# A change to a kernel

A Trainium2 kernel in raw Bass. Each change is traced through the code before it is run; then its result is given, and at the end why.

## The inputs

From the reference program:

~~~python
D_MODEL = 1024
BATCH = 1
SEQ = 512
DEPTH = 1
N_META = 16
ATTN_HEADS = 4
ATTN_HEAD_DIM = 64
ATTN_VALUE_DIM = 2 * ATTN_HEAD_DIM
ATTN_WIDTH = ATTN_HEADS * ATTN_VALUE_DIM
CONV_WIDTH = D_MODEL - ATTN_WIDTH
CONV_K = 3
MIX_WIDTH = ATTN_WIDTH + CONV_WIDTH
IN_PROJ_WIDTH = 3 * ATTN_WIDTH + 3 * CONV_WIDTH
N_EXPERTS = 16
EC_CAPACITY_FACTOR = 2
D_FF_EXPERT = 2 * D_MODEL
ROPE_THETA = 10000.0
Q_BLOCK = 128
NORM_EPS = 1e-6
DEPTH_2 = 2
CHUNK = 64
N_MEM = 256
N_A_LAYERS = DEPTH_2 // 2
N_B_LAYERS = DEPTH_2 - N_A_LAYERS
EPS = 1e-6
M_HEADS = 4
M_HEAD_DIM = D_MODEL // M_HEADS
M_WIDTH = M_HEADS * M_HEAD_DIM
CONV_W = 4
B_HEADS = 8
QK_NOPE = 128
QK_ROPE = 64
QK_HEAD = QK_NOPE + QK_ROPE
V_HEAD = 128
B_WIDTH = B_HEADS * V_HEAD
Q_LORA = 384
KV_LORA = 256
MEM_HEADS = 4
MEM_HEAD_DIM = 128
MEM_WIDTH = MEM_HEADS * MEM_HEAD_DIM
A_IN = 2 * M_WIDTH + 3 * M_WIDTH + 2 * M_HEADS + 2 * MEM_WIDTH
B_IN = Q_LORA + B_WIDTH + 2 * MEM_WIDTH
A_MIX = M_WIDTH + MEM_WIDTH
def setup_inputs(seed=0):
    out = dict(first_inputs(seed))
    for name, value in second_inputs(seed + 1).items():
        if name != "x":
            out[name + "_2"] = value
    return out
def setup_inputs(seed=0):
    import zlib
    import numpy as np
    out = dict(_drawn_inputs(seed))
    spreads = {}
    factors = {'lambda_q1': 8.0,
     'attn_subln_g': 4.578,
     'ffn_norm_g': 4.658,
     'a_norm_2': 6.581,
     'a_conv_b_2': 64.0,
     'a_ig_bias_2': 200.0,
     'a_h_norm_2': 8.0,
     'b_norm_2': 8.0,
     'b_q_lat_norm_2': 8.0,
     'b_q_gain_2': 8.0,
     'kv_norm_2': 8.0,
     'kv_lat_norm_2': 8.0,
     'k_gain_2': 8.0,
     'mem_norm_2': 8.0,
     'mem_q_gain_2': 8.0,
     'mem_k_gain_2': 8.0}
    for name, (base, spread) in spreads.items():
        noise = np.random.default_rng([zlib.crc32(name.encode()), seed]).standard_normal(out[name].shape)
        drawn = base * np.exp(spread * noise) if base else spread * noise
        out[name] = __import__('jax').numpy.asarray(drawn.astype(out[name].dtype))
    for name, factor in factors.items():
        out[name] = (out[name] * factor).astype(out[name].dtype)
    return out
~~~

## The kernel

This version passes the check below. Parts that the changes do not touch are left out, as marked.

~~~python
from contextlib import ExitStack
import numpy as np
import concourse.bass as bass
from concourse import mybir
F32 = mybir.dt.float32
F32R = mybir.dt.float32r
U32 = mybir.dt.uint32
ALU = mybir.AluOpType
ACT = mybir.ActivationFunctionType
AX = mybir.AxisListType
P = 128
D = 1024
KD = D // P
META = 16
SEQ = 512
L1 = META + SEQ
TILES1 = [(i * P, min(P, L1 - i * P)) for i in range(-(-L1 // P))]
TILES2 = [(i * P, P) for i in range(SEQ // P)]
HALF1 = L1 // 2
EPS = 1e-6
LAM_INIT = 0.2
AH, AV = 4, 128
NE = 16
CAP = 2 * L1 // NE
FF = 2 * D
FH = FF // 2
ROUNDS = -(-CAP // 8)
MEM = 256
MH, MDH = 4, 256
MW = MH * MDH
MEMH, MEMD = 4, 128
BH = 8
NOPE, ROPE = 128, 64
QKH = NOPE + ROPE
QL, KVL = 384, 256
NEG = -1.0e30
SLOT = 2048
NSLOT = 12
NPIECE, NSPLIT = 6, 3
MIXING = ([(5120, 8), (5128, 256), (5384, 256), (5640, 256), (5896, 256)] + [(256 * i, 256) for i in range(12)]
          + [(start + 256 * i, 256) for i in range(4) for start in (4096, 3072)])
TWO_PI = 2.0 * np.pi
PI_A = 6.28125
PI_B = float(np.float32(np.round((TWO_PI - PI_A) * 2 ** 19) / 2 ** 19))
PI_C = float(np.float32(TWO_PI - PI_A - PI_B))
ROUND = 12582912.0
def fixed_tables():
    i = np.arange(P)
    ident = np.eye(P)
    rot = np.zeros((P, P))
    for m in range(P):
        if m % 64 < 32:
            rot[m + 32, m] = -1.0
        else:
            rot[m - 32, m] = 1.0
    upto = (i[:, None] <= i[None, :])
    ones = np.ones((P, P))
    after = (i[:, None] > i[None, :])
    causal = np.where(i[None, :] > i[:, None], NEG, 0.0)
    chunk = np.where(i[None, :] // 64 > i[:, None] // 64, NEG, 0.0)
    freq = (np.float32(10000.0) ** (-np.arange(0, 64, 2, dtype=np.float32) / np.float32(64))).astype(np.float32)
    freqs = np.broadcast_to(freq[None, :], (P, 32))
# ... lines 63 to 69 stand in the diff
    def __init__(self, sem):
        self.sem, self.count = sem, 0
    def on(self, engine):
        def step(ins):
            self.count += 1
            ins.then_inc(self.sem, 1)
            engine.wait_ge(self.sem, self.count)
        return step
class Machine:
    def __init__(self, nc, ctx, dram):
        self.nc, self.ctx, self.dram = nc, ctx, dram
        self.stage, self.stage_sems, self.cooling, self.cleared = 0, [], [], []
        self.ps = ctx.enter_context(nc.psum_tensor("ps", [P, 8, 512], F32))
        self.ring_at = 16640
        self.keep_at = self.ring_at + NSLOT * SLOT * 4
        self.keep_end = self.keep_at
        self.ring = self.at("ring", [P, NSLOT, SLOT], self.ring_at)
        self.low_ring = self.ring_at + 6 * SLOT * 4
        self.pieces = self.at("pieces", [P, NPIECE, SLOT], self.low_ring)
        self.high = self.at("pieces_high", [P, NSPLIT, SLOT], self.ring_at, F32R)
        self.low_part = self.at("pieces_low", [P, NSPLIT, SLOT], self.ring_at + NSPLIT * SLOT * 4, F32R)
        self.gaps = [self.ring_at + 3 * SLOT * 4 * i + 2 * SLOT * 4 for i in range(2)]
        self.masks = self.keep("masks", [P, 7 * P + 32])
        self.ident = self.masks[:, 0:P]
        self.rot = self.masks[:, P:2 * P]
        self.upto = self.masks[:, 2 * P:3 * P]
        self.after = self.masks[:, 3 * P:4 * P]
        self.causal = self.masks[:, 4 * P:5 * P]
        self.chunk = self.masks[:, 5 * P:6 * P]
        self.ones = self.masks[:, 6 * P:7 * P]
        self.freqs = self.masks[:, 7 * P:7 * P + 32]
        self.cols = self.keep("cols", [P, 2, P])
        self.eps = self.keep("eps", [P, 1])
        self.lam = self.keep("lam", [P, 1])
        self.gpe = self.keep("gpe", [P, 2, ROPE])
        self.gate_bias = self.keep("gate_bias", [P, 2 * MH])
        self.arena = self.keep_end
        self.dve_steps = Steps(self.lasting("dve_step"))
        self.act_steps = Steps(self.lasting("act_step"))
        self.pool_steps = Steps(self.lasting("pool_step"))
        self.block_loaded = [self.lasting("block_loaded0"), self.lasting("block_loaded1")]
        self.block_free, self.first_sent = {}, {}
        self.first_loaded = self.lasting("first_loaded")
        self.sent = 0
        self.taken = 0
        self.blocks = []
        self.experts_sent = 0
        self.expert_loaded = [self.lasting(f"expert_loaded{i}") for i in range(NPIECE)]
    def lasting(self, name):
        return self.ctx.enter_context(self.nc.semaphore(name))
    def sem(self, name):
        s = self.nc.alloc_semaphore(name)
        self.stage_sems.append(s)
        return s
    def clear_early(self, sems):
        self.stage_sems = [s for s in self.stage_sems if all(s is not x for x in sems)]
        for s in sems:
            self.nc.gpsimd.sem_clear(s)
# ... lines 128 to 133 left out
        self.cooling, self.cleared, self.stage_sems = self.cleared + self.stage_sems, [], []
        self.stage += 1
    def at(self, name, shape, offset, dt=F32):
        return self.nc.alloc_sbuf_tensor_at(name, shape, dt, offset=offset)
    def keep(self, name, shape, dt=F32):
        t = self.at(name, shape, self.keep_end, dt)
        size = 4 * int(np.prod(shape[1:]))
        self.keep_end += -(-size // 32) * 32
        return t
    def area(self, name, shape, offset, dt=F32):
        assert self.arena + offset + 4 * int(np.prod(shape[1:])) <= 229344, name
        return self.at(name, shape, self.arena + offset, dt)
    def low(self, name, shape, offset):
        assert offset + 4 * int(np.prod(shape[1:])) <= 6 * SLOT * 4
# ... lines 148 to 208 left out
        self.count = self.done = self.place = self.before = None
class SplitGemm:
    def __init__(self, m, name, jobs, slots, banks=8, bank_order=None, bank_waits=None):
# ... lines 212 to 222 left out
        count, n_ready, ring, last_in = {"act": 0, "dve": 0}, 0, 0, {}
        for j, job in enumerate(jobs):
            _, k, cols = self.block(j)
            n_units = self.main_units(j)
            self.first_unit.append(len(self.units))
# ... lines 228 to 233 left out
            for unit in new:
# ... lines 235 to 247 left out
                self.units.append(unit)
# ... lines 249 to 307 left out
    def products(self, pe, after=None, start=0, stop=None):
# ... lines 309 to 362 left out
        ins = self.jobs[unit.job]["take"](None, unit.u, self.psum(unit))
# ... lines 364 to 367 left out
    def split(self, which, engine, after=None, start=0):
# ... lines 369 to 404 left out
class PairGemm(SplitGemm):
# ... lines 406 to 412 left out
    def psum(self, unit):
        pair = self.m.ps[:, 2 * unit.bank:2 * unit.bank + 2, :]
        if self.jobs[unit.job]["kind"] == "features":
            return pair[:, :, 0:HALF1]
        tiles = TILES1[2 * unit.u:2 * unit.u + 2]
        return pair[0:tiles[0][1], 0:len(tiles), 0:256]
    def multiply(self, pe, unit, w, a, first, last):
        psum, u = self.psum(unit), unit.u
        for i, (x, y) in enumerate(((0, 0), (0, 1), (1, 0))):
            for b in range(psum.shape[1]):
                if self.jobs[unit.job]["kind"] == "features":
                    lhs, rhs = w[:, x, u * P:(u + 1) * P], a[:, y, b * HALF1:(b + 1) * HALF1]
# ... lines 425 to 429 left out
class FeatureGemm:
    def __init__(self, m, name, kept, takes, pair, slots):
        self.m, self.kept, self.takes = m, kept, takes
        self.ns, self.n_steps = len(slots), 2 * len(takes)
        self.psum = m.ps[:, pair:pair + 2, 0:HALF1]
# ... lines 435 to 456 left out
    def multiply(self, pe, s):
# ... lines 458 to 462 left out
        for i in range(4):
            k = 4 * a + i
            for n, (x, y) in enumerate(((0, 0), (0, 1), (1, 0))):
                for b in range(2):
                    ins = pe.matmul(self.psum[:, b, :], w[:, x, i, :], self.kept[:, k, y, b * HALF1:(b + 1) * HALF1],
# ... lines 468 to 482 left out
def first_layer_stage(m, tok, hn, qk, v, raw, turns, rot_work, kept, slots, late_slots, mixed, names, at, start_at, scales_at,
                      out_slots, load_early, beside):
    others = len(m.stage_sems)
    nc, ps, dram = m.nc, m.ps, m.dram
    nt = len(TILES1)
    halved = lambda t: t.rearrange("p (a b) -> p a b", a=2)
    scale = 64.0 ** -0.5
    tok_junk = m.area("n1_junk", [P, D], start_at)
    stage = m.area("gain_rows", [P, 2, P], start_at + 4096)
    lq = m.area("lambda_rows", [P, 4, 64], start_at + 5120)
    lw = m.area("lambda_work", [P, 2, 64], start_at + 6144)
    ls = m.area("lambda_sums", [P, 4], start_at + 6656)
    mix_rows = m.area("mix_rows", [KD, P], start_at + 6688)
    mix_cols = m.area("mix_cols", [P, KD], start_at + 7200)
    diagonal = m.area("n1_diagonal", [P, L1], start_at + 7232)
    tok_ss = m.area("n1_ss", [P, 3, nt], start_at + 10272)
    scales = m.area("n1_scales", [P, L1], scales_at)
    n1 = {name: m.sem("n1_" + name) for name in
          "cleared first small mix_turned mix_taken squared root inverse turned evicted diagonal spread spread_taken".split()}
    wide = m.lasting("n1_wide")
    gains_turned, gains_taken = m.sem("gains_turned"), m.sem("gains_taken")
    sums, lambda_exps, lambda_ready = m.sem("lambda_sums_ready"), m.sem("lambda_exps_ready"), m.sem("lambda_ready")
    turns_loaded = m.sem("turns_loaded")
    tokens = [m.sem(f"tokens{t}_loaded") for t in range(nt)]
    came = [32] + [16] * (nt - 1)
    order = (0, 1, 2, 4, 3)
    to, m.col_of, loads = 0, {}, []
    for name, src in names:
        k = src.shape[0]
        if to < P and to + k > P:
            to = P
        m.col_of[name] = to
        loads.append((src, to // P, to % P, k))
        to += k
    assert to <= 2 * P
    n_small = 1 + len(loads)
    def take_qk(n0, scale=1.0):
        return lambda step, u, psum: nc.scalar.activation(halved(qk[:, n0 + u, :]), psum, ACT.Copy, scale=scale)
    def take_raw(n):
        return lambda psum: nc.vector.tensor_tensor(halved(raw[:, n, :]), psum, halved(scales[:]), ALU.mult)
    def take_v(c):
        def f(step, u, psum):
            if c == 0 and u == 0:
                nc.scalar.wait_ge(n1["inverse"], 1)
            for b in range(psum.shape[1]):
                rows, t = psum.shape[0], 2 * u + b
                ins = nc.scalar.activation(v[0:rows, t, 256 * c:256 * (c + 1)], psum[:, b, :], ACT.Copy,
                                           scale=tok_ss[0:rows, 2, t:t + 1])
            return ins
        return f
    takes = [("features", "act", take_qk(2 * i, scale if i < 2 else 1.0)) for i in range(4)]
    takes += [("tokens", "act", take_v(c)) for c in range(2)]
    takes += [("features", "dve", lambda step, u, psum, i=i: take_raw(i + u)(psum)) for i in (0, 4)]
    jobs = [dict(kind=kind, act=hn, engine=engine, take=take, early=True) for kind, engine, take in takes]
    jobs[0]["ready"] = {0: [(n1["evicted"], 2 * nt - 1)], 4: [(n1["evicted"], 2 * nt)]}
    for j, job in enumerate(jobs):
        job["split" if j else "keep"] = lambda k: kept[:, k]
    g = PairGemm(m, "in1", jobs, slots, banks=3)
    late = FeatureGemm(m, "late1", kept, [take_raw(i) for i in (8, 9, 2, 6, 10, 3, 7, 11)], 6, late_slots)
# ... lines 542 to 549 stand in the diff
    e = m.area("da_e", [P, 3, 2, L1], at)
    at += 24 * L1
    st = m.area("da_st", [P, 4, 8], at)
    ss = m.area("da_ss", [P, 3, len(TILES1) * AH], at + 128)
    qz = m.area("da_qz", [P, 3, 2, P], at + 384)
    junk = m.area("da_junk", [P, AV], at + 3456)
    shifted = m.area("da_conv", [P, L1], at + 3968)
    spare = m.low_ring + 64 * L1
    pt = m.at("da_pt", [P, 2, len(TILES1), P], spare)
    o = m.at("da_o", [P, len(TILES1), AH, AV], spare + 8 * len(TILES1) * P)
    s = {name: m.sem("da_" + name) for name in
         "scored maxed q_ready exped weights turned pt_ready summed o_ready squared root scaled o_turned cleared "
         "mixed_taken convolved".split()}
    nu = len(units)
    ready = {AH + c: [(s["convolved"], c + 1)] for c in range(4)}
    ready[AH].append((s["scored"], 2 * nu))
    ready[0] = [(s["mixed_taken"], nt)]
    bank_waits = {i: [(s["exped"], 2 * nu)] for i in range(4)}
    bank_waits.update({i: [(s["pt_ready"], nu)] for i in (4,)})
    bank_waits.update({i: [(s["mixed_taken"], nt)] for i in (5, 6)})
    own = m.stage_sems[others:]
    out = out_gemm(m, "out1", mixed, tok, TILES1, out_slots, ready, [4, 5, 6, 0, 1, 2, 3, 7], banks=7,
                   bank_waits=bank_waits)
    out_on_tensor, out_on_scalar, out_on_vector = beside
    o_bank = lambda t: 5 + t % 3
    rows = lambda u: TILES1[units[u][1]][1]
    pair = lambda i: slice(2 * i, 2 * i + 2)
    with nc.Block() as block:
        @block.sync
        def _(sp):
            x = dram["x"][0]
            sp.dma_start(m.masks[:, 0:P], dram["masks"][:, 0:P]).then_inc(n1["first"], 16)
            sp.dma_start(mix_rows[:], dram["mix_norm_g"][0].rearrange("(k p) -> k p", p=P)).then_inc(n1["first"], 16)
            sp.dma_start(tok[0:META, 0, :], dram["meta_tokens"]).then_inc(tokens[0], 16)
            sp.dma_start(tok[META:P, 0, :], x[0:P - META, :]).then_inc(tokens[0], 16)
            for t in order[1:]:
                t0, n = TILES1[t]
                sp.dma_start(tok[0:n, t, :], x[t0 - META:t0 - META + n, :]).then_inc(tokens[t], 16)
            m.send_blocks(sp, 1)
            sp.wait_ge(n1["cleared"], 1)
            for src, g_, to, k in loads:
                sp.dma_start(stage[to:to + k, g_, :], src).then_inc(n1["small"], 16)
            sp.dma_start(m.masks[:, P:], dram["masks"][:, P:]).then_inc(n1["small"], 16)
            sp.dma_start(turns[:], dram["turns"]).then_inc(turns_loaded, 16)
            m.send_blocks(sp, 18)
            sp.wait_ge(late.used, late.n_steps)
            load_early(sp)
            out.send(sp)
        @block.tensor
        def _(pe):
            def turn_tokens():
                pe.wait_ge(n1["first"], 32)
                pe.transpose(ps[:, 4, 0:KD], mix_rows[:], m.ident[0:KD, 0:KD]).then_inc(n1["mix_turned"], 1)
                u = 0
                for t in order:
                    n = TILES1[t][1]
                    pe.wait_ge(tokens[t], came[t])
                    for half in range(2):
                        if u >= 4:
                            pe.wait_ge(n1["evicted"], u - 3)
                        for k in range(4):
                            f = 4 * half + k
                            ins = pe.transpose(ps[:, u % 4, k * P:k * P + n], tok[0:n, t, f * P:(f + 1) * P],
                                               m.ident[0:n, 0:n])
                        ins.then_inc(n1["turned"], 1)
                        u += 1
            def spread_scales():
                pe.wait_ge(n1["small"], 16 * n_small)
                pe.wait_ge(n1["diagonal"], nt)
                for a in range(2):
                    ins = pe.matmul(ps[:, 6 + a, 0:HALF1], m.ones, diagonal[:, a * HALF1:(a + 1) * HALF1],
                                    start=True, stop=True)
                ins.then_inc(n1["spread"], 1)
            def turn_gains():
                pe.wait_ge(n1["spread_taken"], 3)
# ... lines 625 to 637 stand in the diff
                pe.wait_ge(s["q_ready"], 2 * u + 3)
                if u:
                    pe.wait_ge(s["exped"], 2 * u + i - 1)
                else:
                    pe.wait_ge(g.out["dve"], 2 + i)
                for a in range(2):
                    ins = pe.matmul(ps[0:n, 2 * i + a, 0:HALF1], qz[:, u % 3, i, 0:n],
                                    qk[:, 4 + h, a * HALF1:(a + 1) * HALF1], start=True, stop=True)
                ins.then_inc(s["scored"], 1)
            def turn(u, tiles):
                n = rows(u)
                if 0 in tiles:
                    pe.wait_ge(s["weights"], u + 1)
                    if u == 0:
                        pe.wait_ge(g.out["dve"], 4)
                elif u >= 1:
                    pe.wait_ge(s["o_ready"], u)
                for k in tiles:
                    k0, w = TILES1[k]
                    ins = pe.transpose(ps[0:w, 4 + k // 4, (k % 4) * P:(k % 4) * P + n],
                                       e[0:n, u % 3, 0, k0:k0 + w], m.ident[0:n, 0:n])
                ins.then_inc(s["turned"], 1)
            def values(u):
                h, t = units[u]
                n = TILES1[t][1]
                pe.wait_ge(s["pt_ready"], u + 1)
                for k, (k0, w) in enumerate(TILES1):
                    ins = pe.matmul(ps[0:n, 5, 0:AV], pt[0:w, u % 2, k, 0:n],
                                    v[0:w, k, h * AV:(h + 1) * AV], start=(k == 0), stop=(k == nt - 1))
# ... lines 667 to 676 stand in the diff
                if u in step_of:
                    late.multiply(pe, step_of[u])
                if u < nu:
                    scores(u, 0)
                if u >= 2:
                    turn(u - 2, range(4, 5))
                if u < nu:
                    scores(u, 1)
                if u >= 2:
                    values(u - 2)
            for i in range(len(step_of), late.n_steps):
                late.multiply(pe, i)
            def turn_o(t):
                n = TILES1[t][1]
                pe.wait_ge(s["scaled"], t + 1)
                if t == 0:
                    pe.wait_ge(s["o_ready"], nu)
                    pe.wait_ge(late.took, late.n_steps // 2)
                if t >= 3:
                    pe.wait_ge(s["mixed_taken"], t - 2)
                for h in range(AH):
                    ins = pe.transpose(ps[:, o_bank(t), h * P:h * P + n], o[0:n, t, h, :], m.ident[0:n, 0:n])
                ins.then_inc(s["o_turned"], 1)
            out.products(pe, stop=1)
            for t in range(3):
                turn_o(t)
            out.products(pe, start=1, stop=2)
            for t in range(3, nt):
                turn_o(t)
            out.products(pe, out_on_tensor(pe), start=2)
        @block.scalar
        def _(act):
            def exps(u, i):
                n = rows(u)
                b = u % 3
                act.wait_ge(s["maxed"], 2 * u + i + 1)
                if u >= 3:
                    act.wait_ge(s["turned"], 2 * (u - 2))
                nc.scalar.activation(e[0:n, b, i, :].rearrange("p (a c) -> p a c", a=2),
                                     ps[0:n, pair(i), 0:HALF1], ACT.Exp, bias=st[0:n, u % 4, i:i + 1],
                                     accum_out=st[0:n, u % 4, 2 + i:3 + i]).then_inc(s["exped"], 1)
            def take_turned(u):
                n = rows(u)
                act.wait_ge(s["turned"], 2 * u + 1)
                nc.scalar.activation(pt[:, u % 2, 0:4, 0:n],
                                     ps[:, 4, :].rearrange("p (k c) -> p k c", k=4)[:, :, 0:n], ACT.Copy)
            def take_last_turned(u):
                n, w = rows(u), TILES1[-1][1]
                act.wait_ge(s["turned"], 2 * u + 2)
                nc.scalar.activation(pt[0:w, u % 2, 4, 0:n], ps[0:w, 5, 0:n], ACT.Copy).then_inc(s["pt_ready"], 1)
            def take_values(u):
                h, t = units[u]
                n = TILES1[t][1]
                act.wait_ge(s["summed"], u + 1)
                nc.scalar.activation(o[0:n, t, h, :], ps[0:n, 5, 0:AV], ACT.Copy,
                                     scale=st[0:n, u % 4, 4:5]).then_inc(s["o_ready"], 1)
            def squares():
                act.wait_ge(n1["cleared"], 1)
                nc.scalar.activation(tok_ss[:, 1, 0:1], m.eps[:], ACT.Sqrt)
                for i, t in enumerate(order):
                    n = TILES1[t][1]
                    act.wait_ge(tokens[t], came[t])
                    nc.scalar.activation(tok_junk[0:n, :], tok[0:n, t, :], ACT.Square, scale=D ** -0.5,
                                         accum_out=tok_ss[0:n, 0, t:t + 1]).then_inc(n1["squared"], 1)
                    act.wait_ge(n1["squared"], i + 1)
            def root():
                nc.scalar.activation(tok_ss[:, 1, :], tok_ss[:, 0, :], ACT.Sqrt, bias=m.eps[:, 0:1]).then_inc(n1["root"], 1)
            def exp_lambda():
                act.wait_ge(sums, 2)
                nc.scalar.activation(ls[:, 2:4], ls[:, 0:2], ACT.Exp).then_inc(lambda_exps, 1)
            squares()
            work = {2: [root], 20: [exp_lambda]}
            for i in range(late.ns):
                work.setdefault(n_early - 2 + i, []).append(lambda i=i: late.high_of(act, i))
            g.split("act", act, work)
            for u in range(nu + 2):
                if u >= 2:
                    take_turned(u - 2)
                i = step_of.get(u)
                if u >= 2:
                    take_last_turned(u - 2)
                if u < nu:
                    exps(u, 0)
                if u >= 2:
                    take_values(u - 2)
                if u < nu:
                    exps(u, 1)
                if i is not None and i + late.ns < late.n_steps:
                    late.high_of(act, i + late.ns)
            out.highs(act, 0)
            act.wait_ge(s["squared"], nu)
            nc.scalar.activation(ss[:, 1, :], ss[:, 0, :], ACT.Sqrt, bias=m.eps[:, 0:1]).then_inc(s["root"], 1)
            out.split("act", act, out_on_scalar(act), start=1)
        @block.vector
# ... lines 771 to 782 stand in the diff
                n, b = rows(u), u % 3
                of = lambda c, w=1: st[0:n, u % 4, c:c + w]
                dve.wait_ge(s["exped"], 2 * u + 2)
                step(nc.vector.reciprocal(of(4, 2), of(2, 2)))
                step(nc.vector.scalar_tensor_tensor(out=of(6), in0=of(5), scalar=m.lam[0:n, :], in1=of(2),
                                                    op0=ALU.mult, op1=ALU.mult))
                nc.vector.scalar_tensor_tensor(out=e[0:n, b, 0, :], in0=e[0:n, b, 1, :], scalar=of(6),
                                               in1=e[0:n, b, 0, :], op0=ALU.mult,
                                               op1=ALU.add).then_inc(s["weights"], 1)
            def squares(u):
                h, t = units[u]
                n = TILES1[t][1]
                dve.wait_ge(s["o_ready"], u + 1)
                nc.vector.tensor_tensor_reduce(
                    out=junk[0:n, :], in0=o[0:n, t, h, :], in1=o[0:n, t, h, :], scale=1.0 / AV, scalar=0.0,
                    op0=ALU.mult, op1=ALU.add,
                    accum_out=ss[0:n, 0, t * AH + h:t * AH + h + 1]).then_inc(s["squared"], 1)
                dve.wait_ge(s["squared"], u + 1)
            def maxima(u):
                n = rows(u)
                for i in range(2):
                    dve.wait_ge(s["scored"], 2 * u + i + 1)
                    nc.vector.tensor_reduce(st[0:n, u % 4, i:i + 1], ps[0:n, pair(i), 0:HALF1],
                                            AX.XY, ALU.max, negate=True).then_inc(s["maxed"], 1)
            def take_tokens():
                dve.wait_ge(n1["mix_turned"], 1)
                nc.vector.tensor_copy(mix_cols[:], ps[:, 4, 0:KD]).then_inc(n1["mix_taken"], 1)
                dve.wait_ge(n1["mix_taken"], 1)
                u = 0
                for t in order:
                    t0, n = TILES1[t]
                    for half in range(2):
                        dve.wait_ge(n1["turned"], u + 1)
                        bank = ps[:, u % 4, :].rearrange("p (k c) -> p k c", k=4)[:, :, 0:n]
                        gain = spread(mix_cols[:, 4 * half:4 * half + 4], n)
                        nc.vector.tensor_tensor(hn[:, 4 * half:4 * half + 4, t0:t0 + n], bank, gain,
                                                ALU.mult).then_inc(n1["evicted"], 1)
                        u += 1
            def invert():
                dve.wait_ge(n1["root"], 1)
                nc.vector.reciprocal(tok_ss[:, 2, :], tok_ss[:, 1, :]).then_inc(n1["inverse"], 1)
                dve.wait_ge(n1["inverse"], 1)
                for t, (t0, n) in enumerate(TILES1):
                    nc.vector.tensor_scalar(diagonal[:, t0:t0 + n], m.ident[:, 0:n], tok_ss[:, 2, t:t + 1], None,
                                            ALU.mult).then_inc(n1["diagonal"], 1)
            def take_scales():
                dve.wait_ge(n1["spread"], 1)
                dve.wait_ge(turns_loaded, 16)
                spread_out = ps[:, 6:8, 0:HALF1]
                nc.vector.tensor_copy(halved(scales[:]), spread_out).then_inc(n1["spread_taken"], 1)
                for i in range(2):
                    nc.vector.tensor_tensor(halved(turns[:, i, :]), spread_out, halved(turns[:, i, :]),
                                            ALU.mult).then_inc(n1["spread_taken"], 1)
                dve.wait_ge(n1["spread_taken"], 3)
            def take_gains():
                dve.wait_ge(gains_turned, 1)
                nc.vector.tensor_copy(m.cols[:].rearrange("p a b -> p (a b)"), ps[:, 6, 0:2 * P]).then_inc(gains_taken, 1)
                dve.wait_ge(gains_taken, 1)
                step(nc.vector.tensor_scalar(m.col("subln"), m.col("subln"), 1.0 - LAM_INIT, None, ALU.mult))
# ... lines 842 to 850 left out
                step(nc.vector.tensor_scalar(m.lam[:], m.lam[:], -LAM_INIT, None, ALU.add))
                dve.sem_inc(lambda_ready, 1)
            nc.vector.memset(m.eps[:], EPS)
            nc.vector.memset(tok_ss[:], 1.0)
            nc.vector.memset(ss[:], 1.0).then_inc(s["cleared"], 1)
            nc.vector.memset(stage[:], 0.0).then_inc(n1["cleared"], 1)
            dve.wait_ge(s["cleared"], 1)
            dve.wait_ge(n1["cleared"], 1)
            take_tokens()
            after = {3: [invert], 8: [take_scales], 11: [take_gains], 18: [sum_lambda], 24: [take_lambda]}
            for n in range(8):
                after.setdefault(turn_at[n] + 3, []).append(lambda n=n: turn(n))
            for i in range(late.ns):
                after.setdefault(n_early - 2 + i, []).append(lambda i=i: late.low_of(dve, i))
            g.split("dve", dve, after)
            for u in range(nu + 4):
                if 1 <= u <= nu:
                    combine(u - 1)
                i = step_of.get(u)
                if i is not None and i % 2:
                    late.take(dve, i // 2)
                if u < nu:
                    maxima(u)
                if u >= 4:
                    squares(u - 4)
                if i is not None and i + late.ns < late.n_steps:
                    late.low_of(dve, i + late.ns)
            def take_o(tiles):
                for t in tiles:
                    t0, n = TILES1[t]
                    dve.wait_ge(s["o_turned"], t + 1)
                    bank = ps[:, o_bank(t), :].rearrange("p (k c) -> p k c", k=4)[:, :, 0:n]
                    nc.vector.tensor_scalar(mixed[:, 0:AH, t0:t0 + n], bank, m.col("subln"), None,
                                            ALU.mult).then_inc(s["mixed_taken"], 1)
            out.lows(dve, 0)
            dve.wait_ge(s["root"], 1)
            step(nc.vector.reciprocal(ss[:, 2, :], ss[:, 1, :]))
            for t, (_, n) in enumerate(TILES1):
                nc.vector.tensor_tensor(o[0:n, t], o[0:n, t], spread(ss[0:n, 2, t * AH:(t + 1) * AH], AV),
                                        ALU.mult).then_inc(s["scaled"], 1)
            late.take(dve, late.n_steps // 2 - 1)
            dve.wait_ge(late.took, late.n_steps // 2)
            out.lows(dve, 1)
            take_o(range(3))
            out.lows(dve, 2)
            take_o(range(3, nt))
            out.split("dve", dve, out_on_vector(dve), start=3)
        @block.gpsimd
        def _(pool):
            step = m.pool_steps.on(pool)
            p = nc.gpsimd
            pool.wait_ge(tokens[order[-1]], came[order[-1]])
            for i, name in enumerate(("lambda_q1", "lambda_k1", "lambda_q2", "lambda_k2")):
                pool.dma_start(lq[:, i, :], dram[name].to_broadcast([P, 64])).then_inc(wide, 16)
            for i, src in enumerate((dram["b_q_gain_2"], dram["k_gain_2"].unsqueeze(0))):
                pool.dma_start(m.gpe[:, i, :], src[:, NOPE:].to_broadcast([P, ROPE])).then_inc(wide, 16)
            for i, name in enumerate(("a_ig_bias_2", "a_fg_bias_2")):
                pool.dma_start(m.gate_bias[:, MH * i:MH * (i + 1)],
# ... lines 909 to 914 stand in the diff
                t0, n = TILES1[t]
                if u >= 3:
                    pool.wait_ge(s["scored"], 2 * (u - 2))
                for i in range(2):
                    d = slice(64 * i, 64 * i + 64)
                    p.tensor_copy(qz[d, u % 3, i, 0:n], qk[d, h, t0:t0 + n]).then_inc(s["q_ready"], 1)
                    pool.wait_ge(s["q_ready"], 2 * u + i + 2)
            work = iter(())
            for u in range(nu):
                queries(u)
                if u in chunks:
                    for ins in work:
                        step(ins)
                    if chunks[u][0]:
                        pool.sem_inc(s["convolved"], 1)
                    c, needs = chunks[u]
                    pool.wait_ge(late.took, needs)
                    work = convolution(m, raw, mixed, shifted[:], c)
                for _, ins in zip(range(2), work):
                    step(ins)
            for ins in work:
                step(ins)
            pool.sem_inc(s["convolved"], 1)
            pool.wait_ge(late.took, late.n_steps // 2)
            for ins in convolution(m, raw, mixed, raw[:, 0, :], 3):
                step(ins)
            pool.sem_inc(s["convolved"], 1)
            pool.wait_ge(out.high, out.high_count(len(out.steps)))
            pool.wait_ge(out.low, out.low_count(len(out.steps)))
            pool.wait_ge(out.used, KD + 1)
            m.clear_early(own)
def out_gemm(m, name, mixed, x, tiles, slots, ready=None, order=None, **banks):
    def take(c):
        def f(step, u, psum):
            to = x[0:tiles[u][1], u, c * 512:(c + 1) * 512]
            return m.nc.vector.tensor_tensor(to, psum, to, ALU.add)
        return f
    more = {"order": order} if order else {}
    return SplitGemm(m, name, [dict(kind="tokens", act=mixed, tiles=tiles, engine="dve", take=take(c), ready=ready or {},
                                    **more) for c in range(2)], slots, **banks)
def out_stage(m, name, mixed, x, tiles, slots, ahead=2, tail=None, banks=8, beside=(None, None, None), head=None,
              ready=None):
    out_gemm(m, name, mixed, x, tiles, slots, ready, banks=banks).stage(ahead, tail, *beside, head=head)
class KeptGemm(SplitGemm):
    def __init__(self, m, name, jobs, slots, banks, dve_steps, weights=None):
        self.dve_steps, self.given = dve_steps, weights
        self.pool_low = m.sem(f"{name}_pool_low")
        super().__init__(m, name, jobs, slots, banks=banks)
    def place_splits(self, slots):
        self.w_split = [self.m.at(f"{self.name}_w{i}", [P, 2, 512], at, F32R) for i, at in enumerate(slots)]
    def block(self, j):
        return (None, KD, 512)
    def count_blocks(self):
        if not self.given:
            for j in range(len(self.jobs)):
                self.m.block_free[self.first + j] = (self.m.stage, self.used, KD * (j + 1))
            self.m.taken += len(self.jobs)
    def weights(self, s):
# ... lines 973 to 1046 left out
def memory_rows(m, mem_x, mem_split, at):
    nc, ps = m.nc, m.ps
# ... lines 1049 to 1070 left out
    def on_scalar(act):
# ... lines 1072 to 1087 left out
        work = {4: [squares], 6: [scale]}
        for pair in range(4):
            work.setdefault(FIRST + 3 + 2 * pair, []).append(lambda pair=pair: highs(pair))
        return work
    def on_vector(dve):
# ... lines 1093 to 1102 left out
        work = {5: [invert]}
        for pair in range(4):
            work.setdefault(FIRST + 3 + 2 * pair, []).append(lambda pair=pair: lows(pair))
# ... lines 1106 to 1113 left out
def router_stage(m, h, w, w_loaded, mem_split, mk_rows, mv, ht, normed, small, slots, first_rows, xg):
    nc, ps = m.nc, m.ps
# ... lines 1116 to 1121 left out
    at = small + 416 + 4 * SETS * L1
# ... lines 1123 to 1149 left out
    with nc.Block() as block:
# ... lines 1151 to 1161 left out
        def _(pool):
# ... lines 1163 to 1165 left out
            nc.gpsimd.indirect_dma_start(
                out=xg[:], out_offset=None, in_=m.xhat[:],
                in_offset=bass.IndirectOffsetOnAxis(ap=first_rows[:, 0:1], axis=0)).then_inc(m.gathered, 16)
# ... lines 1169 to 1295 left out
class FinalWork:
# ... lines 1297 to 1320 left out
    def on_tensor(self, pe):
        m, s, ps = self.m, self.s, self.m.ps
# ... lines 1323 to 1344 left out
        work = {1: [lambda: place(0), lambda: place(1)], 2: [lambda: place(2)], 4: [lambda: place(3)]}
        work[0] = [lambda: self.keys.turn(pe)]
        work[7] = [lambda: pe.wait_ge(self.keys.ready, 2)]
        for u in range(8):
            work.setdefault(14 if u == 6 else 12 + u // 2, []).append(lambda u=u: turn(u))
# ... lines 1350 to 1353 left out
        count = 0
# ... lines 1355 to 1395 left out
        step = m.dve_steps.on(dve)
# ... lines 1397 to 1441 left out
def experts_stage(m, at, memory, final, rows_in, xg, mk):
    nc, ps = m.nc, m.ps
# ... lines 1444 to 1474 left out
    m.scattered = m.lasting("ex_scattered")
# ... lines 1476 to 1487 left out
    with nc.Block() as block:
# ... lines 1489 to 1716 left out
        def _(pool):
            def gather(count):
                wait_counted(pool, rows_ready, count - 1, pool_passed)
                nc.gpsimd.indirect_dma_start(
                    out=xg[:], out_offset=None, in_=m.xhat[:],
                    in_offset=bass.IndirectOffsetOnAxis(ap=rows_in[:, 0:1], axis=0)).then_inc(gathered, 16)
            def scatter(e):
                wait_counted(pool, y_done, e + 1, pool_passed)
                nc.gpsimd.indirect_dma_start(
                    out=m.resid[:], out_offset=bass.IndirectOffsetOnAxis(ap=rows_out[:, 0:1], axis=0),
# ... lines 1727 to 1742 left out
    nc, ps = m.nc, m.ps
# ... lines 1744 to 1895 left out
def mixing_stage(m, hn, qk, v, y, mq, mk, mv, x, gained, r, at, out_slots, beside):
    nc, ps = m.nc, m.ps
# ... lines 1898 to 1904 left out
    to = m.area("ml_tanh", [P, 2, SEQ], at + 18496)
# ... lines 1906 to 1920 left out
    reach = m.area("xl_reach", [P, 4, 4, MH], at + 384)
# ... lines 1922 to 1986 left out
    ready[0].append((s["scored"], 16))
# ... lines 1988 to 1998 left out
    def add(work, at, f):
        work.setdefault(at, []).append(f)
# ... lines 2001 to 2008 left out
    with nc.Block() as block:
# ... lines 2010 to 2019 left out
        def _(pe):
# ... lines 2021 to 2055 left out
            def scores(u):
# ... lines 2057 to 2063 left out
                for k in range(2):
                    ins = pe.matmul(ps[:, 5, 0:(t + 1) * P], qk[:, 2 * h + k, t * P:(t + 1) * P],
                                    qk[:, 8 + 2 * h + k, 0:(t + 1) * P], start=(k == 0), stop=(k == 1))
# ... lines 2067 to 2140 left out
        def _(act):
            def silu(n):
                act.wait_ge(s["conv_done"], n + 1)
                nc.scalar.activation(qk[:, n, :], acc[:, n % 2, :], ACT.Silu,
# ... lines 2145 to 2228 left out
        def _(dve):
# ... lines 2230 to 2390 left out
            for u, (h, t) in enumerate(units):
                work.setdefault(begin(h, t) + 8, []).insert(0, lambda u=u: squares(u))
# ... lines 2393 to 2406 left out
def latent_stage(m, x, xt, kt, kpt, qt, qpt, v, y, mqt, slots):
    nc, ps = m.nc, m.ps
# ... lines 2409 to 2428 left out
    ang = m.area("ro_ang", [P, 4, 32], 55296 + 64)
    turns = m.area("ro_k", [P, 4, 32], 55296 + 576)
    cos = m.area("ro_cos", [P, 4, 32], 55296 + 1088)
    sin = m.area("ro_sin", [P, 4, 32], 106496 + 512)
    at = 106496
# ... lines 2434 to 2467 left out
    cleared = m.sem("qpt_cleared")
# ... lines 2469 to 2518 left out
    def add(work, s, f):
        work.setdefault(s, []).append(f)
    with nc.Block() as block:
# ... lines 2522 to 2602 left out
        def _(act):
# ... lines 2604 to 2617 left out
            def sine():
                act.wait_ge(reduced, 1)
                nc.scalar.activation(cos[:], ang[:], ACT.Sin, scale=0.5)
                nc.scalar.activation(sin[:], ang[:], ACT.Sin).then_inc(sines, 1)
# ... lines 2622 to 2707 left out
        def _(dve):
# ... lines 2709 to 2725 left out
            def angles():
                dve.wait_ge(pos_loaded, 64)
                step(nc.vector.tensor_copy(posf[:], pos[:]))
                step(tt(ang[:], spread(posf[:], 32), m.freqs.unsqueeze(1).to_broadcast([P, 4, 32]), ALU.mult))
                step(ts(turns[:], ang[:], 1.0 / TWO_PI, None, ALU.mult))
                step(ts(turns[:], turns[:], ROUND, None, ALU.add))
                step(ts(turns[:], turns[:], -ROUND, None, ALU.add))
            def reduce_angles():
                for part in (PI_A, PI_B, PI_C):
                    step(stt(out=ang[:], in0=turns[:], scalar=-part, in1=ang[:], op0=ALU.mult, op1=ALU.add))
                ts(ang[:], ang[:], 3.1415925, -3.1415925, ALU.min, ALU.max).then_inc(reduced, 1)
            def rotation(g1, g2, to_cos, to_sin):
                g1, g2 = [x.unsqueeze(1).to_broadcast([P, 4, 32]) for x in (g1, g2)]
                tt(to_cos[:, :, 0:32], cos[:], g1, ALU.mult)
                tt(to_cos[:, :, 32:64], cos[:], g2, ALU.mult)
                stt(out=to_sin[:, :, 0:32], in0=sin[:], scalar=-1.0, in1=g2, op0=ALU.mult, op1=ALU.mult)
                return tt(to_sin[:, :, 32:64], sin[:], g1, ALU.mult)
            def build_tables():
                dve.wait_ge(sines, 1)
                step(tt(cos[:], cos[:], cos[:], ALU.mult))
                step(ts(cos[:], cos[:], -2.0, 1.0, ALU.mult, ALU.add))
# ... lines 2747 to 2863 left out
def two_blocks(nc, dram):
    with ExitStack() as ctx:
# ... lines 2866 to 2872 left out
        def columns(w, widths, start=0):
            k = w.shape[0] // P
            for c in widths:
                m.blocks.append((w[:, start:start + c], k, c))
# ... lines 2877 to 2923 left out
        qk = m.area("qk1", [P, KD, L1], 20480 + feat)
        v = m.area("v1", [P, len(TILES1), AH * AV], 20480 + 2 * feat)
        at = 20480 + 2 * feat + 10240
        raw = m.area("raw1", [P, 12, L1], at)
        turns = m.area("turns1", [P, 2, L1], at + 48 * L1)
        work = at + 56 * L1
        rot_work = m.area("rot_work", [P, 2, L1], work)
# ... lines 2931 to 2937 left out
        router_w_loaded = m.lasting("router_w_loaded")
# ... lines 2939 to 2942 left out
        first_layer_stage(m, h, hn, qk, v, raw, turns, rot_work, kept, m.gaps + [m.arena + work + 8 * L1], late_slots,
# ... lines 2944 to 2950 left out
        m.gathered = m.lasting("ex_gathered")
        m.high_done, m.low_done = m.lasting("ex_high_done"), m.lasting("ex_low_done")
# ... lines 2953 to 2959 left out
        m.memory_loaded = [m.lasting(f"mem_weights_loaded{i}") for i in range(2)]
        grow = m.area("fin_gain", [P, D], 86016)
        m.grow_loaded = m.lasting("fin_gain_loaded")
# ... lines 2963 to 2972 left out
        qk = m.low("qk2", [P, 16, SEQ], 16384)
# ... lines 2974 to 2976 left out
        work = 81920
        mixing_stage(m, hn, qk, v, y, mq, mk[0], mv[0], x, gained, roots, work,
# ... lines 2979 to 2992 left out
        for hd in range(BH):
            for t in range(4):
                c, w = slice(t * P, (t + 1) * P), (t + 1) * P
                units.append(dict(scores=[(qt[:, hd, c], kt[:, hd, 0:w]), (qpt[:, hd, c], kpt[:, hd // 2, 0:w])],
# ... lines 2997 to 3016 left out
def kernel(**inputs):
# ... lines 3018 to 3023 left out
    masks, turns, numbers = fixed_tables()
    given = {name: _np.ascontiguousarray(inputs[name]) for name in INPUTS}
    given["masks"], given["turns"], given["numbers"] = masks, turns, numbers
# ... lines 3027 to 3029 left out
    dram["out"] = nc.dram_tensor("out_0", (1, SEQ, D), _mybir.dt.float32, kind="ExternalOutput").ap()
# ... lines 3031 to 3033 left out
~~~

## The check

Each version is built for the chip and then run in the instruction-level simulator with its race detector on. The run must end, and the outputs must be finite and agree with the reference within bounds. A version can fail by a data race, a semaphore race, a deadlock, NaN or inf, wrong values, a read of memory that it has not written, or a refusal by the build. The simulator fills memory that was never written with NaN and refuses most reads of bytes that still belong to an earlier tile.

## Change 1, to the kernel above

~~~diff
--- before.py
+++ after.py
@@ -63,7 +63,8 @@
     masks = np.concatenate([ident, rot, upto, after, causal, chunk, ones, freqs], axis=1).astype(np.float32)
     ang = (np.arange(L1, dtype=np.float32)[:, None] * freq[None, :]).astype(np.float32)
     ang = np.concatenate([ang] * 4, axis=1).T
-    turns = np.stack([np.cos(ang), np.sin(ang)], axis=1).astype(np.float32)
+    sign = np.where(i % 64 < 32, -1.0, 1.0)[:, None]
+    turns = np.stack([np.cos(ang), sign * np.sin(ang)], axis=1).astype(np.float32)
     numbers = np.arange(META, L1, dtype=np.float32)[None, :]
     return np.ascontiguousarray(masks), np.ascontiguousarray(turns), np.ascontiguousarray(numbers)
 class Steps:
@@ -542,8 +543,9 @@
     step_of = {u: i for i, u in enumerate((0, 1, 2, 3, 5, 6, 8, 10, 11, 13, 15, 16, 18, 20))}
     chunks = {4: (0, 1), 8: (1, 2), 15: (2, 5)}
     n_early = len(g.steps)
-    rotated = m.sem("in1_rotated")
+    swapped = [m.lasting(f"in1_swapped{i}") for i in range(2)]
     rot_taken = m.sem("in1_rot_taken")
+    rot_added = m.sem("in1_rot_added")
     qk_turned = m.sem("in1_qk_turned")
     turn_at = [g.units[n].place + 1 + 3 * (n % 2) for n in range(8)]
     units = [(h, t) for h in range(AH) for t in range(len(TILES1))]
@@ -625,13 +627,6 @@
                 for i in range(2):
                     ins = pe.transpose(ps[:, 6, i * P:(i + 1) * P], stage[:, i, :], m.ident)
                 ins.then_inc(gains_turned, 1)
-            def rotate(n):
-                pe.wait_ge(g.out["act"], n + 1)
-                pe.wait_ge(*((rot_taken, n) if n else (gains_taken, 1)))
-                for a in range(2):
-                    ins = pe.matmul(ps[:, 6 + a, 0:HALF1], m.rot, qk[:, n, a * HALF1:(a + 1) * HALF1],
-                                    start=True, stop=True)
-                ins.then_inc(rotated, 1)
             def scores(u, i):
                 h, t = units[u]
                 n = TILES1[t][1]
@@ -667,10 +662,8 @@
                 ins.then_inc(s["summed"], 1)
             turn_tokens()
             work = {5: [spread_scales], 8: [turn_gains]}
-            for n in range(8):
-                work.setdefault(turn_at[n], []).append(lambda n=n: rotate(n))
             g.products(pe, work)
-            pe.wait_ge(rot_taken, 8)
+            pe.wait_ge(gains_taken, 1)
             for u in range(nu + 2):
                 if u >= 2:
                     turn(u - 2, range(4))
@@ -771,12 +764,13 @@
         def _(dve):
             step = m.dve_steps.on(dve)
             def turn(n):
-                dve.wait_ge(rotated, n + 1)
-                nc.vector.tensor_tensor(halved(rot_work[:, n % 2, :]), ps[:, 6:8, 0:HALF1],
-                                        halved(turns[:, 1, :]), ALU.mult).then_inc(rot_taken, 1)
+                dve.wait_ge(swapped[n % 2], 4 * 16 * (n // 2 + 1))
+                nc.vector.tensor_tensor(rot_work[:, n % 2, :], rot_work[:, n % 2, :], turns[:, 1, :],
+                                        ALU.mult).then_inc(rot_taken, 1)
                 step(nc.vector.tensor_tensor(qk[:, n, :], qk[:, n, :], turns[:, 0, :], ALU.mult))
                 dve.wait_ge(rot_taken, n + 1)
-                step(nc.vector.tensor_tensor(qk[:, n, :], qk[:, n, :], rot_work[:, n % 2, :], ALU.add))
+                nc.vector.tensor_tensor(qk[:, n, :], qk[:, n, :], rot_work[:, n % 2, :], ALU.add).then_inc(rot_added, 1)
+                dve.wait_ge(rot_added, n + 1)
                 if n == 7:
                     dve.sem_inc(qk_turned, 1)
             def combine(u):
@@ -909,6 +903,15 @@
                                dram[name].to_broadcast([P, MH])).then_inc(wide, 16)
             p.memset(qz[:], 0.0).then_inc(s["q_ready"], 1)
             pool.wait_ge(s["q_ready"], 1)
+            def swap(n):
+                pool.wait_ge(g.out["act"], n + 1)
+                if n >= 2:
+                    pool.wait_ge(rot_added, n - 1)
+                for b in range(4):
+                    here, there = 32 * b, 32 * (b ^ 1)
+                    pool.dma_start(rot_work[here:here + 32, n % 2, :], qk[there:there + 32, n, :]).then_inc(swapped[n % 2], 16)
+            for n in range(8):
+                swap(n)
             pool.wait_ge(qk_turned, 1)
             def queries(u):
                 h, t = units[u]
~~~

### Trace

1. The diff, hunk by hunk.
   - `fixed_tables`: plane 1 of `turns` becomes `sign * sin`.
   - Semaphores: `rotated` goes. `swapped[0..1]` (lasting), `rot_added` (stage) come.
   - Tensor: `rotate(n)` on PSUM banks 6-7 is removed.
   - Tensor: the work entries go, and `wait_ge(rot_taken, 8)` becomes `wait_ge(gains_taken, 1)`.
   - Vector `turn(n)`: reads `rot_work` in place instead of PSUM, and counts the last add on `rot_added`.
   - Gpsimd: `swap(n)`, eight times four DMAs from `qk` into `rot_work`, before `wait_ge(qk_turned, 1)`.

2. Sign and values. The old product took `m.rot` as the transposed operand, so output row m was the sum over k of `rot[k, m] * qk[k]`. For m = 5, `rot[37, 5] = -1` gives -qk[37]. For m = 40, `rot[8, 40] = 1` gives qk[8]. The new copy puts qk[37] in row 5 (b = 0, `there` = 32) and qk[8] in row 40 (b = 1, `there` = 0). Rows 64-95 and 96-127 exchange for b = 2, 3. `sign` is -1 where m % 64 < 32, so row 5 gets -qk[37]·sin and row 40 gets +qk[8]·sin. The `[128,1]` sign broadcasts over `[128, 528]`, and the stack is cast to float32. `take_scales` multiplies both planes by the token scale, which leaves the sign alone. Values agree.

3. Does every byte of `rot_work` have a writer before its first read? Slot n % 2 is `[128, 528]`; the four DMAs write partitions 0-31, 32-63, 64-95 and 96-127, 528 floats each. `turn(n)` waits for `4 * 16 * (n // 2 + 1)`: 64 for n = 0 and 1, 128 for n = 2, 256 for n = 6 and 7. Each DMA adds 16, so these are full counts. Covered.

4. Could a later DMA fill the count of an earlier wait on the same `swapped`? The Trainium skill, on DMA, warns that increments of two DMAs in flight on one semaphore mix, so only a total that includes all of them proves landing. For slot 0, swap(0) brings 64. swap(2) first waits for `rot_added` >= 1, which follows the add in turn(0), which follows DVE's wait for 64. So the increments 65-128 come only after the first wait passed. swap(6) waits for `rot_added` >= 5, after turn(4) and its wait for 192. For slot 1, swap(7) waits for 6, after turn(5). Each wait has one possible set of increments.

5. Read and write hazards on `qk` and `rot_work`.
   - `swap(n)` waits `g.out["act"]` >= n + 1. The first four jobs are act feature jobs with two units each, so act unit n writes `qk[:, n, :]`: the DMA reads finished data.
   - `turn(n)` overwrites `qk[:, n]` only after `swapped`, so the DMA reads are done.
   - The first DVE product writes `rot_work` in place and increments `rot_taken`; the `qk` product is a `step` with its own wait; the add follows `wait_ge(rot_taken, n + 1)`. The add increments `rot_added` and DVE waits for n + 1.
   - swap(n) for n >= 2 waits `rot_added` >= n - 1, the count after turn(n - 2), the last reader of that slot. For n = 7, 6 is the count after turn(5).
   All three directions are ordered.

6. Is `turns` ready at turn(0)? `take_scales` sits at DVE place 8 and waits `spread_taken` 3. In the passing code rotate(0) waited for `gains_taken`, raised by DVE at place 11, and turn(0) waited for rotate(0). So turn(0) had to lie after place 11 on DVE, and its place is unchanged. DVE therefore passes take_scales first.

7. Does the weaker tensor wait leave a PSUM reader of banks 6-7 open? Before the late products, those banks hold the spread (read by `take_scales`) and the gains in bank 6 (read by `take_gains`). `turn_gains` waits `spread_taken` 3 before writing, and the new `gains_taken` 1 covers the second read. `turn` no longer touches PSUM, so `late.multiply` need not wait for it on banks 6-7.

8. What else did `rot_taken` 8 order for PE? The scores read rotated `qk[:, 4 + h]` and `qz`. They wait `q_ready` >= 3; pool raises that past 1 only in `queries(0)`, after `qk_turned`, which DVE raises after `rot_added` 8. Score banks 0-3 wait `g.out["dve"]` 2 + i: eighteen units over three pairs put dve units 2, 3 and 4 on pairs 0, 1 and 2, so those waits still cover the last takes. `late.multiply` reads `kept` and the late splits, not `qk`. No order is lost.

9. Can the pool queue and DVE block each other? Before swap(0), pool has issued the lambda, gain and bias DMAs and the `qz` memset, so `wide` does not depend on swap. swap(n) needs act unit n and turn(n - 2); turn(n) needs swap(n). Taking n = 0, 1, 2: swap 0 and 1 wait only on act, turn 0 frees swap 2. The old turn(n) already depended on act unit n through rotate(n), and additionally on a PE position, so DVE gains no earlier dependency inside `g.split`. The end is turn(7), `qk_turned`, then `queries`. No cycle shows.

10. Semaphore clearing. `rot_added` is made before `own` is taken, so `clear_early(own)` clears it. Pool's last wait on it precedes; DVE's last wait precedes its low splits, which pool awaits through `out.low`. `swapped` is lasting and not in that list. The net count grows by two; the total over the kernel cannot be formed from the printed lines.

11. Legality. SBUF to SBUF DMAs on the pool queue take partitions from dim 0, 32 rows of 2112 bytes, same dtype. The DVE products have both inputs starting at partition 0. While DVE holds the shared port, descriptor writing may wait, which costs time only.

12. Earlier writing into `rot_work`: the DMA for n = 0 may now land before `gains_taken`. Whether `start_at` or the late slots overlap `work` stands in lines left out. The extra slot printed beside it starts at `work + 8 * L1`, exactly past the 4224 bytes. Nothing printed shows an overlap.

13. Weighing: the riskiest new access is the swap DMA overwriting `rot_work` for n >= 2, closed by `pool.wait_ge(rot_added, n - 1)`; next is the PSUM reuse by the late products, closed by `gains_taken`. No fault is found; the remaining doubt is the unseen layout and semaphore total. The forecast is a pass.

Verdict before the run: it passes the check (chance of passing: 86 in 100).

### Result

The version passed the check. It also gave the right result on a Trainium2 chip.

## Why change 1 passed

A near version failed with a semaphore race:

~~~text
SemaphoreRace: Pool (I-3817) drains, which waits for semaphore $156  to reach 256, the software DGE's count for the DMAs it queued on it, but the semaphore is at 0 after being decremented or cleared by Pool (I-3783) without a dma_reset: on hardware Pool is still waiting (dma_reset the semaphore before clearing it).
~~~

From that version to this one:

~~~diff
--- before.py
+++ after.py
@@ -544,5 +544,5 @@
     chunks = {4: (0, 1), 8: (1, 2), 15: (2, 5)}
     n_early = len(g.steps)
-    swapped = [m.sem(f"in1_swapped{i}") for i in range(2)]
+    swapped = [m.lasting(f"in1_swapped{i}") for i in range(2)]
     rot_taken = m.sem("in1_rot_taken")
     rot_added = m.sem("in1_rot_added")
~~~

The version holds because the semaphores that the Pool-queued swap DMAs raise are never cleared with the stage: `swapped = [m.lasting(f"in1_swapped{i}") for i in range(2)]`. `m.sem` appends to `stage_sems`; `own = m.stage_sems[others:]` is taken after that line, and `m.clear_early(own)` ends the Pool block with `nc.gpsimd.sem_clear(s)` for each. `m.lasting` enters a semaphore on the context and leaves it out of that list.

The near version differs only in `m.sem` there. Each `swapped` semaphore gets 4 swaps of 4 DMAs at 16, so 256, the count in the message. The message then states the rule: a later Pool drain waits for the software DGE's count, finds 0 after a Pool clear, and would still wait on hardware unless a `dma_reset` comes first. The clear is likely the one from `clear_early(own)`. The passing code already keeps `wide`, raised by Pool DMAs, as `m.lasting("n1_wide")`.

The data side is closed by `pool.wait_ge(rot_added, n - 1)` before a slot is refilled and by `dve.wait_ge(swapped[n % 2], 4 * 16 * (n // 2 + 1))` before it is read.

The trace in hindsight. The forecast was right. Steps 3 to 5 decided the data side: slot waits of 64 to 256, and the refill behind `rot_added`, recount correctly. Step 10 saw "`swapped` is lasting and not in that list" but as bookkeeping; it missed that this choice is what keeps the Pool's drain satisfied, and step 13 ranked the slot refill riskiest. Step 8 says "`late.multiply` reads `kept` and the late splits, not `qk`": supported by `FeatureGemm.multiply`. Steps 8 and 9 lean in part on left-out `SplitGemm` lines for bank rotation and act order; step 12 left the layout open. The pass settles, for the simulator, the overlap doubt of step 12 and the semaphore total of step 10; the chip result was right too. Step 6 says that turn(0) "had to lie after place 11", which is too strong: place 11 itself would also do, since turn(0) is appended behind `take_gains` in that list; its conclusion stands.

To carry over. When a change adds DMAs on the Pool queue, check whether their completion semaphore is cleared by Pool at the stage's end without a `dma_reset`; here it had to stay out of the cleared list.
